# A change to a kernel

A Trainium2 kernel in Tile. Each change is traced through the code before it is run; then its result is given, and at the end why.

## The inputs

From the reference program:

~~~python
D_MODEL = 1024
BATCH = 1
SEQ = 2048
DEPTH = 1
D_MIX = D_MODEL
N_GROUPS = 4
GROUP = D_MIX // N_GROUPS
HEAD_DIM = 64
LRU_BLOCKS = GROUP // HEAD_DIM
LRU_BLOCK_DIM = GROUP // LRU_BLOCKS
LRU_CONV = 4
LRU_C = 8.0
SC_CONV = 3
FOX_HEADS = GROUP // HEAD_DIM
NSA_HEADS = GROUP // HEAD_DIM
CMP_LEN = 32
CMP_STRIDE = 16
CMP_HIDDEN = 128
SLC_BLOCK = 64
SLC_TOPK = 16
WINDOW = 512
Q_BLOCK = 128
REL_BUCKETS = 32
REL_MAX_DIST = 128
D_FF = ((8 * D_MODEL // 3 + 255) // 256) * 256
NEG_INF = -1e30
BIG = 1e30
RMS_EPS = 1e-6
C_LRU_X = 0
C_LRU_G = C_LRU_X + GROUP
C_SC_B = C_LRU_G + GROUP
C_SC_C = C_SC_B + GROUP
C_SC_X = C_SC_C + GROUP
C_FOX_Q = C_SC_X + GROUP
C_FOX_K = C_FOX_Q + GROUP
C_FOX_V = C_FOX_K + GROUP
C_FOX_F = C_FOX_V + GROUP
C_NSA_Q = C_FOX_F + FOX_HEADS
C_NSA_KV = C_NSA_Q + GROUP
C_NSA_G = C_NSA_KV + 6 * HEAD_DIM
N_IN = C_NSA_G + 3 * NSA_HEADS
kernel_name = "hymba_style_hybrid_lru_conv_fox_nsa"
_drawn_inputs = setup_inputs
def setup_inputs(seed: int = 0) -> dict:
    key = jax.random.key(seed)
    ks = jax.random.split(key, 24)
    f32 = jnp.float32
    nl = DEPTH
    def nrm(k, shape, scale):
        return jax.random.normal(k, shape, f32) * scale
    u = jax.random.uniform(ks[7], (nl, GROUP), f32, 0.9, 0.999)
    return {
        'x': jax.random.normal(ks[0], (BATCH, SEQ, D_MODEL), f32),
        'norm_mix': 1.0 + nrm(ks[1], (nl, D_MODEL), 0.02),
        'w_in': nrm(ks[2], (nl, D_MODEL, N_IN), D_MODEL ** -0.5),
        'lru_conv_w': nrm(ks[3], (nl, LRU_CONV, GROUP), LRU_CONV ** -0.5),
        'lru_conv_b': nrm(ks[4], (nl, GROUP), 0.02),
        'lru_w_gates': nrm(ks[5], (nl, 2, LRU_BLOCKS, LRU_BLOCK_DIM, LRU_BLOCK_DIM), LRU_BLOCK_DIM ** -0.5),
        'lru_b_gates': nrm(ks[6], (nl, 2, GROUP), 0.02),
        'lru_lambda': jnp.log(u) - jnp.log1p(-u),
        'sc_conv_w': nrm(ks[8], (nl, SC_CONV, GROUP), SC_CONV ** -0.5),
        'fox_f_bias': 3.0 + nrm(ks[9], (nl, FOX_HEADS), 0.1),
        'fox_qk_norm': 1.0 + nrm(ks[10], (nl, 2, HEAD_DIM), 0.02),
        'nsa_qk_norm': 1.0 + nrm(ks[11], (nl, 4, HEAD_DIM), 0.02),
        'nsa_cmp_pos': nrm(ks[12], (nl, 2, CMP_LEN, HEAD_DIM), 0.1),
        'nsa_cmp_w1': nrm(ks[13], (nl, 2, CMP_LEN, HEAD_DIM, CMP_HIDDEN), (CMP_LEN * HEAD_DIM) ** -0.5),
        'nsa_cmp_w2': nrm(ks[14], (nl, 2, CMP_HIDDEN, HEAD_DIM), CMP_HIDDEN ** -0.5),
        'nsa_gate_bias': nrm(ks[15], (nl, 3 * NSA_HEADS), 0.02),
        'rel_bias': nrm(ks[16], (REL_BUCKETS, NSA_HEADS), 0.2),
        'out_norm': 1.0 + nrm(ks[17], (nl, N_GROUPS, GROUP), 0.02),
        'w_out': nrm(ks[18], (nl, D_MIX, D_MODEL), D_MIX ** -0.5),
        'norm_ffn': 1.0 + nrm(ks[19], (nl, D_MODEL), 0.02),
        'w_gate_up': nrm(ks[20], (nl, D_MODEL, 2 * D_FF), D_MODEL ** -0.5),
        'w_down': nrm(ks[21], (nl, D_FF, D_MODEL), D_FF ** -0.5),
    }
def setup_inputs(seed=0):
    import zlib
    import numpy as np
    out = dict(_drawn_inputs(seed))
    spreads = {}
    factors = {'lru_b_gates': 8.0,
     'fox_f_bias': 39.216,
     'fox_qk_norm': 6.906,
     'nsa_qk_norm': 7.197,
     'nsa_gate_bias': 8.0,
     'out_norm': 3.703,
     'norm_ffn': 5.117,
     'rel_bias': 4.051}
    for name, (base, spread) in spreads.items():
        noise = np.random.default_rng([zlib.crc32(name.encode()), seed]).standard_normal(out[name].shape)
        drawn = base * np.exp(spread * noise) if base else spread * noise
        out[name] = __import__('jax').numpy.asarray(drawn.astype(out[name].dtype))
    for name, factor in factors.items():
        out[name] = (out[name] * factor).astype(out[name].dtype)
    return out
~~~

## The kernel

This version passes the check below. Parts that the changes do not touch are left out, as marked.

~~~python
import itertools
import math
from contextlib import ExitStack
import numpy as np
import concourse.bass as bass
import concourse.tile as tile
from concourse import mybir
from concourse.masks import make_identity
from concourse._compat import with_exitstack
F32 = mybir.dt.float32
F32R = mybir.dt.float32r
AF = mybir.ActivationFunctionType
OP = mybir.AluOpType
PSUM = bass.MemoryType.PSUM
DRAM = bass.MemoryType.DRAM
T = 2048
D = 1024
NT = T // 128
KD = D // 128
G = 256
DFF = 2816
NF = DFF // 128
EPS = 1e-6
BIG = 1e30
TINY = 1.1754943508222875e-38
C_LRU_X, C_LRU_G, C_SC_B, C_SC_C, C_SC_X = 0, 256, 512, 768, 1024
C_FOX_Q, C_FOX_K, C_FOX_V, C_FOX_F = 1280, 1536, 1792, 2048
C_NSA_Q, C_NSA_KV, C_NSA_G = 2052, 2308, 2692
R_MIX, R_FFN, R_CW, R_CB, R_BG, R_LAM, R_SCW, R_ON = 0, 8, 16, 24, 26, 30, 32, 38
R_FQ, R_FK, R_NQ, R_KC, R_KSW, R_POS = 46, 47, 48, 49, 50, 51
NROW = 83
LEAD = 11
PBUFS = 10
NPH = 6
NPF = 3
NS = 2
LATENCY = 0.2
AFTER = {"PE": 0.2, "Activation": 0.13, "DVE": 0.13, "Pool": 0.1}
BEFORE = {"PE": 0.07, "Pool": 0.03}
SLACK = 0.06
ELEAD = 2
SIDE = 16
POOLED = 2
AWAY = 0.0
class Buf:
    def __init__(self, ring):
        self.ring, self.left, self.end = ring, 0, 0.0
class Ring:
    def __init__(self, n):
        self.n, self.taken = n, []
    def room(self):
        if len(self.taken) < self.n:
            return 0.0
        b = self.taken[-self.n]
        return b.end + LATENCY if b.left == 0 else None
class Op:
    def __init__(self, engine, time, key, fn, after=(), take=(), use=(), more=0.0, then=None):
        self.engine, self.time, self.key, self.fn, self.then = engine, time, key, fn, then
        self.take, self.use, self.more = take, tuple(take) + tuple(use), more
        self.ready, self.start, self.end, self.left, self.next = 0.0, None, None, 0, []
        for b in self.use:
            b.left += 1
        for a in after:
            self.needs(a)
    def needs(self, a):
        a.next.append(self)
        self.left += 1
class Plan:
    def __init__(self):
        self.cand = {}
        self.free = {}
        self.order = []
        self.count = 0
        self.pool = 0
    def add(self, op):
        self.count += 1
        if op.left == 0:
            self.cand.setdefault(op.engine, []).append(op)
        return op
    def best(self, op, ways):
        def load(engine):
            return max(self.free.get(engine, 0.0) - op.start, 0.0) + sum(
                o.time for o in self.cand.get(engine, ()) if o.key <= op.key)
        have = {"Activation": load("Activation") + AWAY, "DVE": load("DVE")}
        return min(range(len(ways)), key=lambda i: max(have[e] + ways[i].get(e, 0.0) for e in have))
# ... lines 86 to 93 left out
    def run(self):
        while True:
            best = None
            for engine, ops in self.cand.items():
                starts = [(t, op) for op in ops for t in (self.start_of(op),) if t is not None]
                if starts:
                    t0 = min(t for t, _ in starts)
# ... lines 101 to 105 left out
            _, t, op = best
# ... lines 107 to 109 left out
            self.order.append(op)
            if op.then:
                op.then(op)
            for b in op.take:
                b.ring.taken.append(b)
# ... lines 115 to 117 left out
            for n in op.next:
# ... lines 119 to 121 left out
                if n.left == 0:
                    self.cand.setdefault(n.engine, []).append(n)
# ... lines 124 to 134 left out
def kernel_body(ctx, tc, x, norm_mix, w_in, lru_conv_w, lru_conv_b, lru_w_gates, lru_b_gates,
# ... lines 136 to 139 left out
    PE, ACT, DVE, POOL, SP = nc.tensor, nc.scalar, nc.vector, nc.gpsimd, nc.sync
    x2, out2 = x[0], out[0]
    w_in2, w_out2, wgu, wdn = w_in[0], w_out[0], w_gate_up[0], w_down[0]
    const = ctx.enter_context(tc.tile_pool(name="const", bufs=1, reuse_waits="tile"))
# ... lines 144 to 147 left out
    wo_d = dram.tile([2, 2, D, 512], F32, name="wo_d")
    x1_d = dram.tile([T, D], F32, name="x1_d")
    xt_d = dram.tile([2, KD // 2, 128, T], F32, name="xt_d")
# ... lines 151 to 156 left out
    ssx = const.tile([128, NT, 3], F32, name="ssx")
    BC = ctx.enter_context(ExitStack())
    held = BC.enter_context(tc.tile_pool(name="held", bufs=1, reuse_waits="tile"))
    gates = held.tile([128, NT, 12], F32, name="gates")
    ccol = held.tile([128, 4, NT], F32, name="ccol")
# ... lines 162 to 165 left out
    ssg = held.tile([128, NT, 4, 3], F32, name="ssg")
# ... lines 167 to 173 left out
        DVE.tensor_scalar(acc, e, 2.0, None, op0=OP.add)
# ... lines 175 to 181 left out
        DVE.scalar_tensor_tensor(acc, acc, 2.0, z, op0=OP.mult, op1=OP.mult)
    def newton(r, ms, tmp):
        DVE.scalar_tensor_tensor(tmp, ms, EPS, r, op0=OP.add, op1=OP.mult)
        DVE.scalar_tensor_tensor(tmp, tmp, -0.5, r, op0=OP.mult, op1=OP.mult)
        DVE.scalar_tensor_tensor(r, tmp, 1.5, r, op0=OP.add, op1=OP.mult)
    def rstd(dst, ssq, tmp, mean):
        DVE.tensor_scalar(ssq, ssq, mean, None, op0=OP.mult)
        ACT.activation(tmp, ssq, AF.Sqrt, bias=epsc)
        DVE.reciprocal(dst, tmp)
        newton(dst, ssq, tmp)
    with ExitStack() as A:
        xp = A.enter_context(tc.tile_pool(name="xp", bufs=1, reuse_waits="tile"))
        tri = xp.tile([128, 128], F32, name="tri")
        DVE.memset(tri, 1.0)
        POOL.affine_select(tri, tri, pattern=[[1, 128]], compare_op=OP.is_ge, fill=0.0, base=0, channel_multiplier=-1)
        flg = xp.tile([128, NT, 16], F32, name="flg")
        xh, xl = [], []
        for b in range(4):
            xh.append(xp.tile([128, KD, 512], F32R, name=f"xh{b}"))
            xl.append(xp.tile([128, KD, 512], F32R, name=f"xl{b}"))
        wk = A.enter_context(tc.tile_pool(name="wk", bufs=1, reuse_waits="tile"))
        def wload(pool, name, ui):
            raw = pool.tile([128, KD, 128], F32, name="wraw", tag=name, bufs=2)
            d0 = 0
            for c0, n in COLS2[ui]:
                SP.dma_start(raw[:, :, d0:d0 + n], w_in2[:, c0:c0 + n].rearrange("(k p) c -> p k c", p=128))
                d0 += n
            return raw
        def wsplit(raw, ui):
            wh = wk.tile([128, KD, 128], F32R, name=f"wh{ui % 2}")
            ACT.copy(wh, raw)
            wl = wk.tile([128, KD, 128], F32R, name=f"wl{ui % 2}")
            POOL.tensor_sub(wl, raw, f(wh))
# ... lines 215 to 219 left out
        with ExitStack() as A1:
            wj = A1.enter_context(tc.tile_pool(name="wj", bufs=1, reuse_waits="tile"))
            s1 = A1.enter_context(tc.tile_pool(name="s1", bufs=1, reuse_waits="tile"))
            xs = A1.enter_context(ExitStack())
            xs_pool = xs.enter_context(tc.tile_pool(name="xs", bufs=4, reuse_waits="tile"))
# ... lines 225 to 227 left out
            xt = {}
            def load_x(i):
                xt[i] = xs_pool.tile([128, D], F32, name="xt")
                SP.dma_start(xt[i], x2[i * 128:(i + 1) * 128, :])
# ... lines 232 to 238 left out
            def wchunk(g, q):
                raw = s1.tile([128, 2, 512], F32, name="raw", bufs=2)
                for d0, n, c0 in COLS[g]:
                    SP.dma_start(raw[:, :, d0:d0 + n],
# ... lines 243 to 246 left out
                ACT.copy(wh[:, :, :n], raw[:, :, :n])
                wl = pool.tile([128, 2, 512], F32R, name=f"wl{i}")
                POOL.tensor_sub(wl[:, :, :n], raw[:, :, :n], f(wh[:, :, :n]))
# ... lines 250 to 285 left out
            st = s1.tile([128, NT, 3], F32, name="st")
# ... lines 287 to 292 left out
            def x_block(b):
                step = 1 if b == 0 else 4
                for i0 in range(4 * b, 4 * b + 4, step):
                    tb = slice(i0, i0 + step)
                    for i in range(i0, i0 + step):
                        junk = s1.tile([128, D], F32, name="junk", tag="e1", bufs=2)
                        ACT.activation(junk, xt[i], AF.Square, accum_out=st[:, i, 0:1])
                    rstd(st[:, tb, 2], st[:, tb, 0], st[:, tb, 1], 1.0 / D)
                    for i in range(i0, i0 + step):
                        DVE.tensor_scalar(xt[i], xt[i], st[:, i, 2:3], None, op0=OP.mult)
                for k in range(KD):
                    tp = ps1.tile([128, 512], F32, name="tp")
                    for i in range(4):
                        PE.transpose(tp[:, i * 128:(i + 1) * 128], xt[4 * b + i][:, k * 128:(k + 1) * 128], ident)
                    ACT.activation(xh[b][:, k], tp, AF.Copy, scale=col(R_MIX + k))
                    DVE.scalar_tensor_tensor(xl[b][:, k], tp, col(R_MIX + k), f(xh[b][:, k]), op0=OP.mult,
                                             op1=OP.subtract)
            def rows(g, t):
                b, ls, n = t // 4, slice((t % 4) * 128, (t % 4 + 1) * 128), WIDE[g]
                z = psz.tile([128, 512], F32, name="z")
                for k in range(KD):
                    wh, wl = wts[g, k // 2]
                    mm3(z[:, :n], xh[b][:, k, ls], xl[b][:, k, ls], wh[:, k % 2, :n], wl[:, k % 2, :n], k == 0,
                        k == KD - 1)
# ... lines 317 to 324 left out
            def qk_done(g, t, z):
# ... lines 326 to 329 left out
                ACT.activation(e[:, 0, :n], z[:, :n], AF.Square)
                DVE.tensor_reduce(s8[:, 0, :nh], e[:, 0, :n].rearrange("p (h d) -> p h d", d=64), op=OP.add,
                                  axis=mybir.AxisListType.X)
                rstd(s8[:, 2, :nh], s8[:, 0, :nh], s8[:, 1, :nh], 1.0 / 64)
# ... lines 334 to 351 left out
                later.append(turn)
            ws = {}
            x_block(0)
            params()
            later = []
            for g, done in ((0, qk_done), (1, qk_done), (2, v_done)):
                for t in range(NT):
# ... lines 359 to 362 left out
                    todo, later = later, []
                    for fn in todo:
                        fn()
                    later.append(lambda done=done, g=g, t=t, z=z: done(g, t, z))
                    if g == 0 and t % 4 == 0 and t < 12:
                        x_block(t // 4 + 1)
# ... lines 369 to 374 left out
                    if g == 2 and t in (9, 12):
                        u = (t - 9) // 3
                        ws[u] = wsplit(wload(s1, "raw", u), u)
                    if g == 1 and t in (4, 8, 14, 15):
                        wchunk(2, (4, 8, 14, 15).index(t))
            while later:
                todo, later = later, []
                for fn in todo:
                    fn()
        wr = A.enter_context(tc.tile_pool(name="wr", bufs=2, reuse_waits="tile"))
        with ExitStack() as A2:
            tm = A2.enter_context(tc.tile_pool(name="tm", bufs=2, reuse_waits="tile"))
# ... lines 387 to 393 left out
            def drain():
                todo = later[:]
                del later[:]
                for fn in todo:
                    fn()
# ... lines 399 to 401 left out
            def proj(w, j):
                z = psz.tile([128, 512], F32, name="z")
                for k in range(KD):
                    mm3(z, w[0][:, k, :], w[1][:, k, :], xh[j][:, k], xl[j][:, k], k == 0, k == KD - 1)
# ... lines 406 to 408 left out
            def y_out(g, c, j, y, sq):
                ACT.activation(sq, y, AF.Square)
# ... lines 411 to 419 left out
                if c:
                    later.append(sums)
# ... lines 422 to 426 left out
            def wo_prep(k, n):
# ... lines 428 to 430 left out
                POOL.tensor_sub(wo[:, 1], f(wo[:, 1]), f(wo[:, 0]))
                SP.dma_start(wo_d[n, :, k * 128:(k + 1) * 128, :].rearrange("a p c -> p a c"), f(wo))
            def cmp_block(arg, z, j):
# ... lines 434 to 444 left out
                if j == 3:
                    later.append(compress)
            def gelu(dst, v, tmp):
                ACT.activation(tmp, v, AF.Square)
# ... lines 449 to 453 left out
            def compress():
                for i in range(2):
# ... lines 456 to 461 left out
                    for hf in range(2):
                        w1 = wr.tile([128, KD, 128], F32, name="w1", tag="wraw")
# ... lines 464 to 483 left out
                    ACT.activation(k2[:, 0], op[:, :64], AF.Square, accum_out=ss[:, 0:1])
                    rstd(ss[:, 2:3], ss[:, 0:1], ss[:, 1:2], 1.0 / 64)
# ... lines 486 to 496 left out
            def fox_decay():
                a = t1.tile([128, 4, NT], F32, name="fa")
                e = t1.tile([128, 4, NT], F32, name="fe")
                z = t1.tile([128, 4, NT], F32, name="fz")
                s = t1.tile([128, 4, NT], F32, name="fs")
# ... lines 502 to 512 left out
                def sums():
                    PE.matmul(cp[:, 0:64], tri, ef, start=True, stop=True)
                    PE.matmul(cp[:, 64:128], on, ef, start=True, stop=True)
                    DVE.tensor_copy(a, cp[:, 64:128].rearrange("p (h t) -> p h t", t=NT))
                    DVE.memset(z, 1.0)
                    DVE.memset(s, 0.0)
                    for h in range(4):
                        DVE.tensor_tensor_scan(s[:, h, 1:NT], z[:, h, 1:NT], a[:, h, 0:NT - 1], 0.0, op0=OP.mult,
                                               op1=OP.add)
                    DVE.tensor_add(ccol, cp[:, 0:64].rearrange("p (h t) -> p h t", t=NT), s)
                later.append(sums)
            wg = t1.tile([128, 2, 2, 128], F32, name="wg")
            def lru_setup():
                DVE.memset(wg, 0.0)
                for c in range(2):
                    for g in range(2):
                        for hh in range(2):
                            hs = slice(hh * 64, (hh + 1) * 64)
# ... lines 531 to 543 left out
            def bias_tables():
# ... lines 545 to 547 left out
                gts = [tm.tile([128, 2, 384], F32, name="gt", tag="hl") for _ in range(2)]
                for i in range(2):
                    POOL.memset(gts[i], BIG)
                    lo = 0
                    for b in range(32):
# ... lines 553 to 555 left out
                        POOL.tensor_copy(gts[i][:, :, 256 - hi:256 - lo],
# ... lines 557 to 559 left out
            def lrux_block(c, zx, j):
# ... lines 561 to 573 left out
                def fin():
# ... lines 575 to 585 left out
                    POOL.tensor_mul(i, i, xc)
# ... lines 587 to 594 left out
                later.append(fin)
            def lrug_block(c, zg, j):
# ... lines 597 to 599 left out
                def fin():
# ... lines 601 to 603 left out
                    POOL.tensor_mul(ya[:, :512], gg, hf[:, j * 512:(j + 1) * 512])
                    y_out(0, c, j, ya[:, :512], tmp)
                later.append(fin)
# ... lines 607 to 610 left out
            def scc_block(c, z, j):
                tt = tm.tile([128, 516], F32, name="tt", tag="a")
                if j == 0:
                    DVE.memset(tt[:, 0:2], 0.0)
                else:
                    DVE.tensor_copy(tt[:, 0:2], state["tt"][:, 512:514])
                state["tt"] = tt
                js = slice(j * 512, (j + 1) * 512)
                u = full[f"u{c}"][:, js]
                DVE.tensor_mul(tt[:, 2:514], z, u)
                DVE.tensor_scalar(u, tt[:, 2:514], col(R_SCW + 4 + c), None, op0=OP.mult)
                for k in (1, 0):
                    DVE.scalar_tensor_tensor(u, tt[:, k:k + 512], col(R_SCW + 2 * k + c), u, op0=OP.mult,
                                             op1=OP.add)
            def scb_block(c, z, j):
                js = slice(j * 512, (j + 1) * 512)
# ... lines 627 to 631 left out
                later.append(fin)
# ... lines 633 to 643 left out
            wos = [(k, n) for k in range(KD) for n in range(2)]
            raws = {2: wload(wr, "wraw", 2)}
            for ui, j in steps:
# ... lines 647 to 649 left out
                z = proj(ws[ui], j)
# ... lines 651 to 654 left out
                if j == 3:
                    if ui + 2 < len(units):
                        ws[ui + 2] = wsplit(raws.pop(ui + 2), ui + 2)
                    if ui + 3 < len(units):
                        raws[ui + 3] = wload(wr, "wraw", ui + 3)
                if ui > 4 and wos:
                    wo_prep(*wos.pop(0))
                drain()
                fn(arg, z, j)
            drain()
            drain()
# ... lines 666 to 668 left out
    yc = yo.tile([128, NT, 256], F32, name="yc")
    yd = yo.tile([128, NT, 256], F32, name="yd")
    with ExitStack() as B:
# ... lines 672 to 714 left out
        POOL.memset(cf, 0.0)
        POOL.affine_select(cf, cf, pattern=[[-1, 128]], compare_op=OP.is_ge, fill=BIG, base=0, channel_multiplier=1)
        POOL.tensor_copy(cm, cf)
        POOL.tensor_copy(identr, ident)
        def tables():
            def base():
                POOL.memset(win, 0.0)
# ... lines 722 to 725 left out
            def skewed():
                for h in range(4):
                    POOL.affine_select(win[:, h, 0:128], win[:, h, 0:128], pattern=[[1, 128]], compare_op=OP.is_ge,
                                       fill=BIG, base=-1, channel_multiplier=-1)
                POOL.memset(cmt[:, :, 0:112], 0.0)
                POOL.memset(cmt[:, :, 127:248], BIG)
                POOL.tensor_copy(cmt[:, :, 112:127], win[:, :, 415:640:16])
            def blocks():
                POOL.memset(sf, -1.0)
                POOL.memset(sf[0:64, 30:32], BIG)
                POOL.memset(sf[64:128, 31:33], BIG)
                POOL.memset(sc, 3e38)
                POOL.memset(sc[0:64, 32:64], -BIG)
                POOL.memset(sc[64:128, 33:64], -BIG)
# ... lines 740 to 753 left out
        def load_k(ft, half, key):
            hs = slice(half * 64, (half + 1) * 64)
            return Load("k", key, [128, T], kk, "k",
                        lambda k: [(k[0:64], qk_d[ft, 0, hs, :]), (k[64:128], qk_d[ft, 1, hs, :])], 4.0)
        def load_v(i, key):
            return Load("v", key, [128, NT, 128], kv, "v",
                        lambda v: [(v, v_d[i].rearrange("(t p) d -> p t d", p=128))], 5.0)
        def load_q(ft, half, b, n, key, name="q", pool=qp, tag="q"):
            hs = slice(half * 64, (half + 1) * 64)
            src = qk_d[ft][:, hs, b * n:(b + 1) * n].rearrange("a p t -> p a t")
            return Load(name, key, [128, 2, n], pool, tag, lambda q: [(q[0:64], src), (q[64:128], src)], 4.0)
        def split(key, tp, turn, tpb, sel):
# ... lines 766 to 768 left out
            def first():
                x = "ph" if tp["way"] == 0 else "pf"
                new(x, F32 if tp["way"] else F32R)
                for ix, _ in sel:
# ... lines 773 to 776 left out
            def second():
# ... lines 778 to 780 left out
                elif tp["way"] == 0:
                    new("pl")
                    for ix, _ in sel:
                        DVE.tensor_sub(tp["pl"][ix], tp["tp"][ix], f(tp["ph"][ix]))
            def third():
                if tp["way"]:
                    new("pl")
                    POOL.tensor_sub(tp["pl"], tp["pf"], f(tp["ph"]))
            a = add("Activation", sum(0.05 + 0.00083 * n for _, n in sel), key, first, take=[pfb], use=[tpb], after=[turn])
            d = add("DVE", 0.34, key, second, take=[phb], use=[pfb, tpb], after=[a])
            p = add("Pool", 1.23, key, third, take=[plb], use=[pfb, phb], after=[d])
            def choose(op):
                d.time = sum(0.07 + 0.00104 * n for _, n in sel)
# ... lines 794 to 813 left out
        def to_rows(key, c, oc, o, ob_in, last, r, y, new, rop, before):
# ... lines 815 to 829 left out
            def fold():
                t = c["t"]
                if new:
                    POOL.tensor_add(y, t[:, :, 0:64], t[:, :, 64:128])
                else:
                    POOL.tensor_add(y, y, t[:, :, 0:64])
                    POOL.tensor_add(y, y, t[:, :, 64:128])
# ... lines 837 to 848 left out
        def add_unit(u, s0):
# ... lines 850 to 855 left out
            for a in range(2):
# ... lines 857 to 859 left out
                pads.append(pad)
# ... lines 861 to 868 left out
                if u["sel"] and qt >= 8:
                    def both(a=a, qt=qt):
                        c["bt", a] = sm.tile([128, 512], F32, name="bt", tag="bt", bufs=3)
                        POOL.tensor_add(c["bt", a].rearrange("p (b k) -> p b k", k=64),
# ... lines 873 to 877 left out
                    summed.append((bb, prev["bt"][0]))
            lastT = [None, None]
            for n, a, p, pw, w in sorted(order):
# ... lines 881 to 887 left out
                def score(a=a, qt=qt, b0=b0, pw=pw, m=m, more=more, n=n):
                    S = c["S", a, n] = pss.tile([128, 512], F32, name="S", tag="S")
                    qs = slice((qt % 4) * 128, (qt % 4) * 128 + 128)
# ... lines 891 to 919 left out
                if p + pw == w:
                    for x in P[a]:
                        c0, c1 = pads[a] * 128 if x == 0 else 0, min(8, w + pads[a] - 8 * x) * 128
                        def expo(a=a, x=x, c0=c0, c1=c1, n=n):
# ... lines 924 to 926 left out
                            ACT.activation(t, t, AF.Exp, bias=c["mn", a][:, n:n + 1], scale=-1.0,
                                           accum_out=c["sum"][:, x, a:a + 1])
# ... lines 929 to 935 left out
            def sums():
                for a in range(2):
                    if len(exps[a]) == 2:
                        POOL.tensor_add(c["sum"][:, 0, a:a + 1], c["sum"][:, 0, a:a + 1], c["sum"][:, 1, a:a + 1])
# ... lines 940 to 947 left out
            for gi, g in enumerate(groups):
# ... lines 949 to 957 left out
                used = sorted({(a, kt // 8) for _, a, kt in cells})
                runs = []
                for si, sl in enumerate(g):
                    if sl[0] == sl[1]:
                        runs.append((si, sl[0], slice(0, 256)))
                    else:
                        runs += [(si, sl[a], slice(a * 128, (a + 1) * 128)) for a in range(2) if sl[a] is not None]
                A = slice(None)
                if len(g) == 2 and g[1][0] is not None:
                    sel = [((A, A, A), 512)]
                else:
                    sel = [((A, si, A), 256) if sl[0] is not None else ((A, si, slice(128, 256)), 128)
                           for si, sl in enumerate(g)]
                last = gi == len(groups) - 1
                def pv(runs=runs, tp=tp, gi=gi, last=last):
                    if gi == 0:
                        c["o"] = obank[:, next(turns) % 2]
                    todo = [(si, kt, cs, x) for si, kt, cs in runs for x in ("ph", "pl")]
                    for i, (si, kt, cs, x) in enumerate(todo):
                        PE.matmul(c["o"][:, cs], u["v"].tile[:, kt, :], tp[x][:, si, cs], start=gi == 0 and i == 0,
                                  stop=last and i == len(todo) - 1, skip_group_check=True)
# ... lines 979 to 981 left out
                phb, plb, done = split(s, tp, tr, tpb, sel)
# ... lines 983 to 991 left out
        def fox_units(s):
            for h in range(4):
# ... lines 994 to 998 left out
                for g in range(4):
                    tpb = buf("tp")
                    cb.append(buf(("c", g)))
# ... lines 1002 to 1011 left out
                    cops.append(add("Activation", 0.48, key, copy, use=[tpb, cb[-1]], after=[p]))
# ... lines 1013 to 1052 left out
        def add_cmp(p, s):
# ... lines 1054 to 1059 left out
            for a in range(2):
                for g in range(2):
# ... lines 1062 to 1079 left out
                    def expo(a=a, g=g):
                        for h in (2 * g, 2 * g + 1):
                            P = c["P"][:, a, h]
                            ACT.activation(P, P, AF.Exp, bias=c["mn"][:, a, h:h + 1], scale=-1.0,
                                           accum_out=c["sums"][:, a, h:h + 1])
# ... lines 1085 to 1091 left out
                    exps.append(add("Activation", 0.77, key, expo, use=[Pb], after=[b]))
# ... lines 1093 to 1099 left out
            for g in range(2):
# ... lines 1101 to 1108 left out
                phb, plb, done = split(s + 8 + 3 * g, tp, tr, tpb, [((slice(None),) * 3, 512)])
# ... lines 1110 to 1121 left out
            for a in range(2):
                pb = buf("ps")
                prevop = None
                for h in range(4):
# ... lines 1126 to 1129 left out
                    def weigh(a=a, h=h):
                        if h == 0:
                            c["ps", a] = cp.tile([128, 129], F32, name="ps_", bufs=2)
                            POOL.memset(c["ps", a][:, 0:1], 0.0)
                        POOL.tensor_mul(c["ps", a][:, 1:129] if h == 0 else c["tm", a], c["tm", a], c["P"][:, a, h])
                    def gather(a=a):
                        POOL.tensor_add(c["ps", a][:, 1:129], c["ps", a][:, 1:129], c["tm", a])
# ... lines 1137 to 1144 left out
        def select(qt, ps):
# ... lines 1146 to 1153 left out
            w = slice(31 - 2 * qt, 63 - 2 * qt)
# ... lines 1155 to 1171 left out
    HK = KD // 2
    def x_pair(k, ts, x, pair_pool, sum_pool, sum_tag, sum_bufs):
        r = pair_pool.tile([128, 2, 2, 256], F32, name="xr", tag="pair", bufs=2)
        SP.dma_start(r, xt_d[:, k, :, ts].rearrange("c p (r t) -> p c r t", r=2))
        yield
# ... lines 1177 to 1188 left out
        yield
    def x_tiles():
        return [[xd.tile([128, 7, 256], F32R, name=f"x{a}{k}") for k in range(HK)] for a in "hl"]
    with ExitStack() as C:
        w0 = C.enter_context(tc.tile_pool(name="w0", bufs=1, reuse_waits="tile"))
        mp = C.enter_context(tc.tile_pool(name="mp", bufs=2, reuse_waits="tile"))
        xc = C.enter_context(tc.tile_pool(name="xc", bufs=3, reuse_waits="tile"))
# ... lines 1196 to 1199 left out
        def load_w(pool, n):
            ws = []
            for a in range(2):
                ws.append(pool.tile([128, KD, 512], F32R, name=f"wo{a}"))
            for k in range(0, KD, 4):
                for a in range(2):
                    SP.dma_start(f(ws[a][:, k:k + 4]),
                                 wo_d[n, a, k * 128:(k + 4) * 128].rearrange("(k p) c -> p k c", p=128))
            return ws
        def mixed(t):
            ts = slice(t * 128, (t + 1) * 128)
            m = [mp.tile([128, KD, 128], F32R, name=f"m{a}") for a in "hl"]
            for a in range(2):
                SP.dma_start(f(m[a][:, 0:4]), m_d[:, a, :, ts].rearrange("k p t -> p k t"))
            m.append(xc.tile([128, D], F32, name="xt2"))
            SP.dma_start(m[2], x2[ts, :])
            for g, y in ((2, yc), (3, yd)):
                junk = xc.tile([128, 256], F32, name="junk", bufs=1)
                ACT.activation(junk, y[:, t], AF.Square, accum_out=ssg[:, t, g, 0:1])
            rstd(ssg[:, t, :, 2], ssg[:, t, :, 0], ssg[:, t, :, 1], 1.0 / G)
            tp = pst.tile([128, 4, 128], F32, name="tp2")
            for g, y in ((2, yc), (3, yd)):
                for c in range(2):
                    PE.transpose(tp[:, 2 * g + c - 4], y[:, t, c * 128:(c + 1) * 128], ident)
            for k in range(4, KD):
                ACT.activation(m[0][:, k], tp[:, k - 4], AF.Copy, scale=col(R_ON + k))
                DVE.scalar_tensor_tensor(m[1][:, k], tp[:, k - 4], col(R_ON + k), f(m[0][:, k]), op0=OP.mult,
                                         op1=OP.subtract)
            return m
        def wout(t, m):
            xt = m[2]
            for n in range(2):
                ns = slice(n * 512, (n + 1) * 512)
                for g in range(4):
                    px = psx.tile([128, 512], F32, name="px")
                    for k in (2 * g, 2 * g + 1):
                        mm3(px, m[0][:, k], m[1][:, k], wo[n][0][:, k], wo[n][1][:, k], k % 2 == 0, k % 2 == 1)
                    DVE.scalar_tensor_tensor(xt[:, ns], px, ssg[:, t, g, 2:3], xt[:, ns], op0=OP.mult, op1=OP.add)
            SP.dma_start(x1_d[t * 128:(t + 1) * 128, :], xt)
        def norm(t, xt):
            junk = xc.tile([128, D], F32, name="junkx", bufs=1)
            ACT.activation(junk, xt, AF.Square, accum_out=ssx[:, t, 0:1])
            rstd(ssx[:, t, 2:3], ssx[:, t, 0:1], ssx[:, t, 1:2], 1.0 / D)
        def flip(t, xt):
            xo = xc.tile([128, KD, 128], F32, name="xo", bufs=1)
            for k in range(KD):
                if k % 4 == 0:
                    tp = psn.tile([128, 4, 128], F32, name="xp")
                PE.transpose(tp[:, k % 4], xt[:, k * 128:(k + 1) * 128], ident)
                if k % 4 == 3:
                    for i in range(k - 3, k + 1):
                        ACT.activation(xo[:, i], tp[:, i % 4], AF.Copy, scale=col(R_FFN + i))
            SP.dma_start(xt_d[:, :, :, t * 128:(t + 1) * 128].rearrange("c k p t -> p (c k) t"), xo)
        wo = [load_w(w0, 0)]
        nxt = mixed(0)
        wo.append(load_w(w1, 1))
        x0 = x_tiles()
        m, steps = None, []
        for t in range(NT):
            old, m = m if t < NT - 1 else None, nxt
            if t + 1 < NT:
                nxt = mixed(t + 1)
            if old:
                ACT.activation(old[2], old[2], AF.Copy, scale=ssx[:, t - 1, 2:3])
# ... lines 1264 to 1270 stand in the diff
                    pass
    BC.close()
    if stop == "C":
        return dict(x1=x1_d)
    with ExitStack() as Dx:
        tq = Dx.enter_context(tc.tile_pool(name="tq", bufs=4, reuse_waits="tile"))
        rw = Dx.enter_context(tc.tile_pool(name="rw", bufs=2, reuse_waits="tile"))
        fw = Dx.enter_context(tc.tile_pool(name="fw", bufs=2, reuse_waits="tile"))
        hp = Dx.enter_context(tc.tile_pool(name="hp", bufs=2, reuse_waits="tile"))
        ap = Dx.enter_context(tc.tile_pool(name="ap", bufs=1, reuse_waits="tile"))
        psg = Dx.enter_context(tc.tile_pool(name="psg", bufs=5, space=PSUM, reuse_waits="tile"))
        psd = Dx.enter_context(tc.tile_pool(name="psd", bufs=3, space=PSUM, reuse_waits="tile"))
        def load_gu(s, a):
            raw = rw.tile([128, KD, 256], F32, name="guraw")
            c0 = a * DFF + s * 256
            SP.dma_start(raw, wgu[:, c0:c0 + 256].rearrange("(k p) c -> p k c", p=128))
            return raw
        def prep_gu(raw, ws):
            b11, b12, b21, b22 = raw[:, :HK, :128], raw[:, :HK, 128:], raw[:, HK:, :128], raw[:, HK:, 128:]
            tt = rw.tile([128, 3, HK, 128], F32, name="tt", bufs=1)
            def split(n, src, tag, bufs, sub):
                g = [fw.tile([128, n, 128], F32R, name=f"{tag}{a}", bufs=bufs) for a in "hl"]
                ACT.copy(g[0], src)
                sub.tensor_sub(g[1], src, f(g[0]))
                return g
            g1 = split(KD, raw[:, :, :128], "g", 5, POOL)
            ws["B11"] = [a[:, :HK] for a in g1]
            ws["B21"] = [a[:, HK:] for a in g1]
            yield
            DVE.tensor_sub(tt[:, 0], b12, b11)
            DVE.tensor_sub(tt[:, 1], b22, tt[:, 0])
            g2 = split(KD, tt[:, 0:2].rearrange("p a k c -> p (a k) c"), "g", 5, POOL)
            ws["T1"] = [a[:, :HK] for a in g2]
            ws["T2"] = [a[:, HK:] for a in g2]
            yield
            DVE.tensor_sub(b12, b22, b12)
            DVE.tensor_sub(tt[:, 2], b21, tt[:, 1])
            yield
            g3 = split(KD, raw[:, :, 128:], "g", 5, POOL)
            ws["T3"] = [a[:, :HK] for a in g3]
            ws["B22"] = [a[:, HK:] for a in g3]
            yield
            ws["T4"] = split(HK, tt[:, 2], "g4", 2, DVE)
            yield
        def prep_dn(ft, ws, sub):
            raw = fw.tile([128, D], F32, name="dnraw", tag="pair", bufs=2)
            SP.dma_start(raw, wdn[ft * 128:(ft + 1) * 128, :])
            yield
            wh = hp.tile([128, D], F32R, name="dh", bufs=3)
            ACT.copy(wh, raw)
            wl = hp.tile([128, D], F32R, name="dl", bufs=3)
            sub.tensor_sub(wl, raw, f(wh))
            ws[ft] = wh, wl
            yield
        def gate_up(x, ws, ev, gate, step):
            XN = dict(A11=0, A12=1, A22=2, S1=3, S2=4, S3=5, S4=6)
            def product(p, w, a, first):
                for k in range(HK):
                    wh, wl = (v[:, k] for v in ws[w])
                    xh, xl = x[0][k][:, XN[a]], x[1][k][:, XN[a]]
                    PE.matmul(p, wh, xh, start=first and k == 0, stop=False, skip_group_check=True)
                    PE.matmul(p, wl, xh, start=False, stop=False, skip_group_check=True)
                    PE.matmul(p, wh, xl, start=False, stop=k == HK - 1, skip_group_check=True)
                step()
            def bank():
                return psg.tile([128, 256], F32, name="gu")
            def tmp():
                return tq.tile([128, 256], F32, name="tmp")
            p1, p6, p5, p7 = bank(), bank(), bank(), bank()
            product(p1, "B11", "A11", True)
            c1 = tmp()
            ACT.copy(c1, p1)
            product(p6, "T2", "S2", True)
            u2 = tmp()
            DVE.tensor_add(u2, p6, c1)
            product(p5, "T1", "S1", True)
            c5 = tmp()
            ACT.copy(c5, p5)
            product(p7, "T3", "S3", True)
            u3 = tmp()
            DVE.tensor_add(u3, p7, u2)
            product(p1, "B21", "A12", False)
            if gate is None:
                ACT.activation(ev[:, 0], p1, AF.Silu)
            else:
                DVE.tensor_mul(gate[:, 0], p1, gate[:, 0])
            DVE.tensor_add(ev[:, 3], u3, c5)
            product(p5, "B22", "S4", False)
            DVE.tensor_add(ev[:, 1], p5, u2)
            product(p7, "T4", "A22", False)
            DVE.tensor_add(ev[:, 2], p7, u2)
        def gate_set(x, ws, step):
            ev = hp.tile([128, 4, 256], F32, name="gate", tag="ev")
            gate_up(x, ws, ev, None, step)
            ACT.activation(ev[:, 1:], ev[:, 1:], AF.Silu)
            return ev
        def up_set(x, ws, gate, step):
            ev = hp.tile([128, 4, 256], F32, name="up", tag="ev")
            gate_up(x, ws, ev, gate, step)
            DVE.tensor_mul(gate[:, 1:], gate[:, 1:], ev[:, 1:])
            hh = hp.tile([128, 4, 256], F32R, name="hh")
            hl = hp.tile([128, 4, 256], F32R, name="hl2")
            ACT.copy(hh, gate)
            DVE.tensor_sub(hl, gate, f(hh))
            return hh, hl
        def down(b, acc, h, ws, last, step):
            for i in range(4):
                r, ts = i // 2, slice(i % 2 * 128, i % 2 * 128 + 128)
                r0 = b * 512 + i * 128
                for n in range(2):
                    ns = slice(n * 512, (n + 1) * 512)
                    p = psd.tile([128, 512], F32, name="dn")
                    for j in range(2):
                        mm3(p, h[0][:, 2 * r + j, ts], h[1][:, 2 * r + j, ts], ws[j][0][:, ns], ws[j][1][:, ns],
                            j == 0, j == 1)
                    DVE.tensor_add(acc[i][:, ns], p, acc[i][:, ns])
                    if last:
                        SP.dma_start(out2[r0:r0 + 128, ns], acc[i][:, ns])
                    step()
        def last_rows(t):
# ... lines 1391 to 1399 stand in the diff
                tp = psd.tile([128, 512], F32, name="dn")
                for i in range(4):
                    k = k0 + i
                    PE.transpose(tp[:, i * 128:(i + 1) * 128], xt[:, k * 128:(k + 1) * 128], ident)
                for i in range(4):
                    ACT.activation(xo[:, k0 + i], tp[:, i * 128:(i + 1) * 128], AF.Copy, scale=col(R_FFN + k0 + i))
            SP.dma_start(xt_d[:, :, :, ts].rearrange("c k p t -> p (c k) t"), xo)
            yield
        todo = []
        def step():
            while todo:
                try:
                    next(todo[0])
                    return
                except StopIteration:
                    todo.pop(0)
        def drain():
            while todo:
                step()
        def x_block(ts, x):
            pairs = [x_pair(k, ts, x, fw, hp, "ev", 2) for k in range(HK)]
            next(pairs[0])
            for k in range(HK):
                if k + 1 < HK:
                    next(pairs[k + 1])
                yield
                next(pairs[k])
                yield
        NSET = NF // 2
        seq = [(b, s, a) for b in range(4) for s in range(NSET) for a in range(2)]
        raws, gu, dn = {}, {}, {}
        for q in seq[:2]:
            raws[q] = load_gu(*q[1:])
        gu[seq[0]] = {}
        todo.append(prep_gu(raws.pop(seq[0]), gu[seq[0]]))
        drain()
        x = x0
        for b in range(4):
            acc = []
            for i in range(4):
                a = ap.tile([128, D], F32, name=f"acc{i}")
                r0 = b * 512 + i * 128
                SP.dma_start(a, x1_d[r0:r0 + 128, :])
                acc.append(a)
            hs, ds = {}, {}
            def ahead(q):
                n = seq.index(q) + 1
                if n + 1 < len(seq):
                    raws[seq[n + 1]] = load_gu(*seq[n + 1][1:])
                if n < len(seq):
                    gu[seq[n]] = {}
                    todo.append(prep_gu(raws.pop(seq[n]), gu[seq[n]]))
            for s in range(NSET):
# ... lines 1453 to 1460 stand in the diff
                todo.append(prep_dn(2 * s + 1, ds, sub))
                hs[s] = up_set(x, gu.pop((b, s, 1)), gate, step)
                drain()
# ... lines 1464 to 1469 stand in the diff
            down(b, acc, hs.pop(s - 1), (ds.pop(2 * s - 2), ds.pop(2 * s - 1)), True, step)
            drain()
_INS = ['x', 'norm_mix', 'w_in', 'lru_conv_w', 'lru_conv_b', 'lru_w_gates', 'lru_b_gates', 'lru_lambda', 'sc_conv_w',
        'fox_f_bias', 'fox_qk_norm', 'nsa_qk_norm', 'nsa_cmp_pos', 'nsa_cmp_w1', 'nsa_cmp_w2', 'nsa_gate_bias',
        'rel_bias', 'out_norm', 'w_out', 'norm_ffn', 'w_gate_up', 'w_down']
_OUTS = [((1, 2048, 1024), 'float32')]
def kernel(**inputs):
    import numpy as _np
    import concourse.bacc as _bacc
    import concourse.tile as _tile
    from concourse import mybir as _mybir
    from concourse.bass_utils import run_bass_kernel_spmd as _run
    nc = _bacc.Bacc("TRN2", target_bir_lowering=False, num_devices=1)
    arrays, args = {}, []
    for name in _INS:
        a = _np.ascontiguousarray(inputs[name])
        arrays[f"in_{name}_dram"] = a
        args.append(nc.dram_tensor(f"in_{name}_dram", a.shape, _mybir.dt.from_np(a.dtype), kind="ExternalInput").ap())
    for i, (shape, dtype) in enumerate(_OUTS):
        dt = _mybir.dt.from_np(_np.dtype(dtype))
        args.append(nc.dram_tensor(f"out_{i}_dram", shape, dt, kind="ExternalOutput").ap())
    with _tile.TileContext(nc) as tc:
        kernel_body(tc, *args)
    r = _run(nc, [arrays], core_ids=[0])
    got = tuple(r.results[0][f"out_{i}_dram"] for i in range(len(_OUTS)))
    return got[0]
~~~

## The check

Each version is built for the chip and then run in the instruction-level simulator with its race detector on. The run must end, and the outputs must be finite and agree with the reference within bounds. A version can fail by a data race, a semaphore race, a deadlock, NaN or inf, wrong values, a read of memory that it has not written, or a refusal by the build. The simulator fills memory that was never written with NaN and refuses most reads of bytes that still belong to an earlier tile. Tile gives a tile its slot at its first write; tiles of one tag take their slots in the order in which the code first writes them, while other ready work may be reordered; a deadlock over slots is found when the kernel is built.

## Change 1, to the kernel above

~~~diff
--- before.py
+++ after.py
@@ -1264,7 +1264,7 @@
             wout(t, m)
             if old:
                 flip(t - 1, old[2])
-            if t + 2 < NT:
+            if t + 1 < NT:
                 norm(t, m[2])
             if t >= 6 and t % 2 == 0 and t < 14:
                 for _ in x_pair((t - 6) // 2, slice(0, 512), x0, xc, xc, "xsum", 1):
@@ -1391,9 +1391,12 @@
             ts = slice(t * 128, (t + 1) * 128)
             xt = fw.tile([128, D], F32, name="xlast", tag="pair", bufs=2)
             SP.dma_start(xt, x1_d[ts, :])
+            for _ in range(4):
+                yield
             xo = fw.tile([128, KD, 128], F32, name="xo", tag="pair", bufs=2)
-            ACT.activation(xo.rearrange("p k t -> p (k t)"), xt, AF.Square, accum_out=ssx[:, t, 0:1])
-            rstd(ssx[:, t, 2:3], ssx[:, t, 0:1], ssx[:, t, 1:2], 1.0 / D)
+            if t == NT - 1:
+                ACT.activation(xo.rearrange("p k t -> p (k t)"), xt, AF.Square, accum_out=ssx[:, t, 0:1])
+                rstd(ssx[:, t, 2:3], ssx[:, t, 0:1], ssx[:, t, 1:2], 1.0 / D)
             ACT.activation(xt, xt, AF.Copy, scale=ssx[:, t, 2:3])
             yield
             for k0 in (0, 4):
@@ -1453,8 +1456,6 @@
                 ahead((b, s, 0))
                 sub = DVE if s in (0, 1, NSET - 2, NSET - 1) else POOL
                 todo.append(prep_dn(2 * s, ds, sub))
-                if b == 0 and s in (1, 2):
-                    todo.append(last_rows(NT - 3 + s))
                 gate = gate_set(x, gu.pop((b, s, 0)), step)
                 drain()
                 ahead((b, s, 1))
@@ -1464,6 +1465,8 @@
                 if s == NSET - 1 and b < 3:
                     x = x_tiles()
                     todo.append(x_block(slice(b * 512 + 512, b * 512 + 1024), x))
+                if b == 0 and s in (1, 2):
+                    todo.append(last_rows(NT - 3 + s))
                 if s:
                     down(b, acc, hs.pop(s - 1), (ds.pop(2 * s - 2), ds.pop(2 * s - 1)), False, step)
             s = NSET
~~~

### Trace

1. Hunks in order.
 - Phase C: `norm` now also runs at t=14. It touches `ssx[:, 14]`, `junkx` and `m[2]`.
 - `last_rows`: four yields go between the `xlast` DMA and `xo`. Square and `rstd` run only for t=15. Both tiles use `fw` tag `"pair"`, bufs=2.
 - The append before `gate_set` is removed.
 - The append returns after the second `drain()`, just before `down(b, acc, hs.pop(s - 1), ...)`. Its steps now interleave with `down`, sharing `psd` `"dn"` (bufs=3).

2. Is `ssx[:, 14, 2]` written before `last_rows(14)` reads it? With NT=16, `t + 1 < NT` admits t=14, where `m` is `mixed(14)`, and `wout` has already added into `m[2]`. At t=15 `old` is None, so `m[2]` of row 14 is never scaled, and `x1_d` holds the same unscaled rows. `ssx` is in `const`, which outlives C. t=15 still computes its own value under `if t == NT - 1`. Values close.

3. Is `xt_d` for tiles 14 and 15 stored before it is read? Those are columns 1792 to 2047, read by the `x_block` appended at b=2 with slice 1536 to 2048. The stores come from b=0. This closes. For t=14, `xo` is fully written by the eight scaled copies before its DMA.

4. Where do the steps of `last_rows` fall? `todo` is empty after `drain()`, so `down` steps only this generator. `down` makes 4×2=8 banks p1..p8, each followed by `step()`.
 - After p1: the `xlast` DMA, first yield. After p2, p3, p4: the other three yields.
 - After p5: `xo` is allocated; Square and `rstd` if t=15; scale `xt`; yield.
 - After p6: both `tp` banks, eight transposes, copies to `xo`, the store.
 - After p7: the generator ends.
 The `"dn"` order of first writes is therefore p1..p6, tp0, tp1, p7, p8.

5. Who holds the `"pair"` slots? At s=2 the preceding tiles are dnraw4 and dnraw5. dnraw5 is freed only after `ACT.copy(wh, raw)` and `sub.tensor_sub(wl, raw, f(wh))` for ft=5. Those write `dh`5 and `dl`5 under `bufs=3`. In use are dh2, dh3 (weights of `down(1)`) and dh4 (weights of the later `down(2)`), so dh5 needs a slot from dh2 or dh3. Both are read in every group of `down(1)`:
 `mm3(p, ..., ws[j][0][:, ns], ws[j][1][:, ns], j == 0, j == 1)`, including i=3, n=1, which is p8. So dnraw5 stays held until p8's matmuls are done. dnraw4 frees earlier: dh4 needs only dh1 or an older one, released by `down(0)`.

6. Consequence for t=15 at s=2. `xlast` takes one slot (dnraw4's) and keeps it until its transposes are done. `xo` needs the other, dnraw5's. The chain:
 - `xo`'s first write is Square, which waits for dnraw5's release, hence dh5, hence p8.
 - `rstd` reads Square's `accum_out`; `ACT.activation(xt, xt, AF.Copy, scale=ssx[:, t, 2:3])` reads `rstd`'s result.
 - The transposes into tp0 read the scaled `xt`.
 - p7 and p8 follow tp0 and tp1 in the first-write order of tag `"dn"`, so p8 waits for tp0.
 p8 waits for tp0, tp0 for `xo`, `xo` for p8. Can reordering break it? Other ready work may move, but first writes of one tag keep code order, and `xo` has no third slot. The cycle stands on every schedule.

7. Was this cycle absent before the move? Formerly the generator finished in `gate_set`'s steps or its `drain()`, so the `"pair"` order was dnraw(2s), `xlast`, `xo`, dnraw(2s+1). `xo` preceded the tile held by `down(s-1)`. The removed position is what kept them apart.

8. Remaining place: t=14 at s=1. No Square, so tp0 and tp1 can be written; only the copies into `xo` wait for dnraw3, held until `down(0)` ends (dh3 needs dh0 or dh1). tp0 and tp1 hold two of the three `"dn"` slots; p7 and then p8 can pass through the third if slots come from a free pool. That one need not lock. The `x_block` at s=NSET-1 also meets a held `"pair"` slot, but writes no `"dn"` bank, so it closes no loop.

9. Weighing: values, `ssx` and `xt_d` ordering hold. The certain fault is the slot cycle through `"pair"`, `dh`/`dl` and `"dn"` for `last_rows(15)` inside `down(1)`. It should be met as a slot deadlock when the kernel is built, before any value is computed.

Verdict before the run: it deadlocks (chance of passing: 5 in 100).

### Result

The version deadlocked.

~~~text
DeadlockException: Deadlock detected!
Tile acc0_21154 (needed by I-21155, InstDMACopy from kernel.py::1445) is waiting for a slot of tag 'acc0' (without tag= or offset=, a tile's tag is its name) of pool 'ap' (bufs=1); all of that tag's slots are held by acc0_17395.
Tile acc1_21156 (needed by I-21157, InstDMACopy from kernel.py::1445) is waiting for a slot of tag 'acc1' (without tag= or offset=, a tile's tag is its name) of pool 'ap' (bufs=1); all of that tag's slots are held by acc1_17397.
Tile acc2_21158 (needed by I-21159, InstDMACopy from kernel.py::1445) is waiting for a slot of tag 'acc2' (without tag= or offset=, a tile's tag is its name) of pool 'ap' (bufs=1); all of that tag's slots are held by acc2_17399.
Tile acc3_21160 (needed by I-21161, InstDMACopy from kernel.py::1445) is waiting for a slot of tag 'acc3' (without tag= or offset=, a tile's tag is its name) of pool 'ap' (bufs=1); all of that tag's slots are held by acc3_17401.
Tile dh_18278 (needed by I-18279, InstTensorCopy from kernel.py::1320) is waiting for a slot of tag 'dh' (without tag= or offset=, a tile's tag is its name) of pool 'hp' (bufs=3); all of that tag's slots are held by dh_17794, dh_17925, dh_18147.
Tile xo_18330 (needed by I-18331, InstActivation from kernel.py::1398) is waiting for a slot of tag 'pair' of pool 'fw' (bufs=2); all of that tag's slots are held by dnraw_18263, xlast_18296.
Tile hh_18644 (needed by I-18646, InstTensorCopy from kernel.py::1373) is waiting for a slot of tag 'hh' (without tag= or offset=, a tile's tag is its name) of pool 'hp' (bufs=2); all of that tag's slots are held by hh_17931, hh_18284.
Tile up_18845 (needed by I-18940, InstTensorTensor from kernel.py::1357) is waiting for a slot of tag 'ev' of pool 'hp' (bufs=2); all of that tag's slots are held by gate_18384, gate_18714.
[cut]
~~~

## Trying a fix

Step 6 found this fault: xo_18330 at line 1398 is its Square output for t=15, dnraw_18263 and xlast_18296 fill "pair", and dh_18278 is dh5, behind dh_17794, dh_17925 and dh_18147. Row 15's norm needs to precede last_rows, as row 14's already does; phase C has the data.

~~~diff
--- before.py
+++ after.py
@@ -1265,6 +1265,5 @@
             if old:
                 flip(t - 1, old[2])
-            if t + 1 < NT:
-                norm(t, m[2])
+            norm(t, m[2])
             if t >= 6 and t % 2 == 0 and t < 14:
                 for _ in x_pair((t - 6) // 2, slice(0, 512), x0, xc, xc, "xsum", 1):
@@ -1395,7 +1394,4 @@
                 yield
             xo = fw.tile([128, KD, 128], F32, name="xo", tag="pair", bufs=2)
-            if t == NT - 1:
-                ACT.activation(xo.rearrange("p k t -> p (k t)"), xt, AF.Square, accum_out=ssx[:, t, 0:1])
-                rstd(ssx[:, t, 2:3], ssx[:, t, 0:1], ssx[:, t, 1:2], 1.0 / D)
             ACT.activation(xt, xt, AF.Copy, scale=ssx[:, t, 2:3])
             yield
~~~

Without Square, xo is first written by the copies after the transposes. All eight transposes can finish with xlast alone, so xlast frees a "pair" slot for xo before p8. Row 14 at s=1 already has this shape, and the message names no tile of it. Phase C normalises row 15 from the same unscaled m[2], with no new tile. The remaining risk is a second fault in scheduling that the deadlock hid, judged small. Chance of passing: 90 in 100.

The patched version passed the check.

The run confirms that the slot cycle is gone and that the values agree; the patched version was not run on a chip. The patch cures the fault for the check. The added call of `norm` at t=15 does make one more tile, of tag `junkx` with bufs=1, which takes its turn in the slot that the tag already had. The patch gives up running row 15's Square and `rstd` inside `down(1)`: both now stand in phase C. The code shows another place, untested: a destination outside "pair" for that Square would also let the transposes go before `xo` has a slot.

## Why change 1 failed

The rule that decides the case is given in the check: tiles of one tag are first written in code order, so p7 and p8 may not pass tp0 and tp1. Before the change, the `drain()` after `gate_set` ended `last_rows` before `prep_dn(2 * s + 1)` was appended and before `down` began. The groups of `down(1)` then also stood behind its "dn" tiles, but `xo` came before dnraw5 in "pair", so those tiles waited for no group of `down(1)`.

On a chip. The build stops while the instructions are being ordered, so no program exists and nothing reaches a chip.

The trace in hindsight. The trace's forecast of a slot deadlock was right, and steps 4 to 6 decided it: the five yields put the transposes between p6 and p7, and dh5 waits on dh2 or dh3 until p8.

Step 8 was wrong that row 14's copies into `xo` have to wait for dnraw3 until `down(0)` ends: they can use the slot of `xlast` once the eight transposes are done. Its doubt about t=14 is settled. The failing build had already given dh3 its slot, so `down(0)` had ended, and the patched version kept row 14 as it was and passed. Row 15 now has the same shape: once its transposes are done, `xlast` can give its slot to `xo`.

Step 8's claim that `x_block` "writes no `"dn"` bank" rests partly on left-out lines of `x_pair`; the passing run met no deadlock there. The run of the patched version also bears out the values of step 2 for row 14 and the order of step 3. Row 15's norm is no longer where step 2 had it.

To carry over. When a generator is moved to run between the groups of another loop, list for each tag it shares which earlier tiles still hold slots and what frees them. If the freeing instruction is a later group of that same loop, check whether the generator's tiles precede that group in a shared tag's first-write order, and whether they can be written before the held slot is free.
